# A change to a kernel

A Trainium2 kernel in raw Bass. Each change is traced through the code before it is run; then its result is given, and at the end why.

## The inputs

From the reference program:

~~~python
D_MODEL = 1024
BATCH = 1
SEQ = 128
DEPTH = 2
DEC_BATCH = 1
DEC_SEQ = 256
PAST_LEN = 128
GRID_W = 64
EPS = 1e-6
NEG_INF = -1e30
CONV_W = 5
CHUNK = 64
SSD_HEADS = 4
SSD_HEAD_DIM = 64
SSD_WIDTH = SSD_HEADS * SSD_HEAD_DIM
SSD_GROUPS = 2
SSD_STATE = 64
SSD_CONV_CH = SSD_WIDTH + 2 * SSD_GROUPS * SSD_STATE
SSD_COLS = SSD_WIDTH + SSD_CONV_CH + 2 * SSD_HEADS
GDN_HEADS = 4
GDN_HEAD_DIM = 64
GDN_WIDTH = GDN_HEADS * GDN_HEAD_DIM
GDN_COLS = 4 * GDN_WIDTH + 4 * GDN_HEADS
FNET_GROUPS = 4
FNET_GROUP_DIM = 64
FNET_WIDTH = FNET_GROUPS * FNET_GROUP_DIM
FNET_COLS = FNET_WIDTH
ATT_HEADS = 4
ATT_KV_HEADS = 2
ATT_REP = ATT_HEADS // ATT_KV_HEADS
ATT_HEAD_DIM = 64
ATT_WIDTH = ATT_HEADS * ATT_HEAD_DIM
ATT_COLS = ATT_WIDTH + 2 * ATT_KV_HEADS * ATT_HEAD_DIM
WINDOW = 128
ABLOCK = 128
ROPE_THETA = 10000.0
MIX_WIDTH = SSD_WIDTH + GDN_WIDTH + FNET_WIDTH + ATT_WIDTH
IN_COLS = SSD_COLS + GDN_COLS + FNET_COLS + ATT_COLS
PEER_HEADS = 8
PEER_NKEYS = 128
~~~

The reference program's inputs, by name, type and shape:

~~~text
x_prompt: float32 [1, 128, 1024]
x_sample: float32 [1, 256, 1024]
cache_k: float32 [1, 2, 128, 2, 64]
cache_v: float32 [1, 2, 128, 2, 64]
state_ssd: float32 [1, 2, 2, 4, 64, 64]
state_gdn: float32 [1, 2, 2, 4, 64, 64]
c: float32 [1, 1024]
c_ctx: float32 [1024]
w_mod: float32 [2, 1024, 6144]
b_mod: float32 [2, 6144]
norm1_w: float32 [2, 1024]
norm2_w: float32 [2, 1024]
w_in: float32 [2, 1024, 2584]
w_out: float32 [2, 1024, 1024]
ssd_conv_w: float32 [2, 5, 512]
ssd_conv_b: float32 [2, 512]
ssd_A_log: float32 [2, 2, 4]
ssd_dt_bias: float32 [2, 2, 4]
ssd_D: float32 [2, 4]
ssd_norm_w: float32 [2, 256]
gdn_conv_w: float32 [2, 5, 768]
gdn_conv_b: float32 [2, 768]
gdn_A_log: float32 [2, 2, 4]
gdn_dt_bias: float32 [2, 2, 4]
gdn_norm_w: float32 [2, 64]
q_norm_w: float32 [2, 64]
k_norm_w: float32 [2, 64]
att_sink: float32 [2, 4]
peer_w_q: float32 [2, 1024, 2048]
peer_keys: float32 [2, 8, 2, 128, 128]
peer_u: float32 [2, 16384, 1024]
peer_v: float32 [2, 16384, 1024]
~~~

## The kernel

This version passes the check below. Parts that the changes do not touch are left out, as marked.

~~~python
from contextlib import ExitStack
import numpy as np
import concourse.bass as bass
from concourse import mybir
F32 = mybir.dt.float32
U32 = mybir.dt.uint32
ALU = mybir.AluOpType
ACT = mybir.ActivationFunctionType
AX_X = mybir.AxisListType.X
P = 128
D = 1024
DC = D // P
DEPTH = 2
EPS = 1e-6
NEG = -1e30
IN_COLS = 2584
HEADS = 4
HD = 64
CONV_W = 5
LEVELS = 7
PH = 8
TOPK = 16
NKEYS = 128
SLOTS = PH * TOPK
GRID_W = 64
ROPE_THETA = 10000.0
Z0, XBC0, DT0, QKV0, GATE0, AB0, FN0, ATT0 = 0, 256, 768, 776, 1544, 1800, 1816, 2072
GROUP_TILES = [[0], [1, 2]]
UNITS = [(0, 0), (1, 0), (0, 1), (1, 1)]
HB = 4
STEP = 2 * HB
RING = 12
STEPS = SLOTS // STEP
FIRST_CONSTS = 2 * P + 8
CELLS = [(0, 1, 16, 0), (1, 4, 8, 16), (4, 8, 4, 40), (8, 16, 2, 56)]
NCELLS = 72
GROUPS = 4
LANES = P // GROUPS
WCOLS = 4
WCOL_WIDTH = STEP * LANES + LANES
WB = 256
WRING = 2
def seq_tiles(u):
    first = [0, 1, 3, 4][u]
    return [(first + i, t) for i, t in enumerate(GROUP_TILES[UNITS[u][0]])]
def constants():
# ... lines 47 to 53 left out
    lv = []
# ... lines 55 to 83 left out
    parts["iota16"] = np.tile(np.arange(16), (P, 1))
    parts["cell_rows"] = np.tile([at + width * r for a0, a1, width, at in CELLS for r in range(a1 - a0)], (P, 1))
# ... lines 86 to 90 left out
FRONT = [("conv", 4), ("conv", 5), ("tok", 0), ("conv", 6), ("conv", 7), ("tok", 1), ("conv", 0), ("conv", 1), ("l2", 0), ("tok", 2),
         ("conv", 2), ("conv", 3), ("conv", 8), ("conv", 9), ("tok", 3), ("turn", 0), ("fnet", 10), ("fnet", 11), ("turn", 1)]
CONV_ORDER = [j for kind, j in FRONT if kind == "conv"]
CONV_BEFORE = {j: CONV_ORDER[n - 2] for n, j in enumerate(CONV_ORDER) if n >= 2}
SAMPLE_WEAVE = {
# ... lines 96 to 99 left out
FIRST_WEAVE = {
    "intra0": ({k: 1 for k in range(10)}, 1), "scan": ({6: 1, 7: 2}, 2), "fnet": ({}, 1), "attp": ({0: 2}, 1),
    "att0": ({0: 1, 1: 1, 2: 1}, 1), "out": ({3: 4}, 0), "query": ({0: 4}, 8), "topk0": ({}, 0)}
PROMPT_WEAVE = {
# ... lines 104 to 127 left out
def stages_of(u):
    return [k for k, _ in mix_points(u) if isinstance(k, str)]
# ... lines 130 to 177 left out
SHARED = {
# ... lines 179 to 189 left out
    "act_scalars": ["exp_neg", "sums_copied", "decays", "qk_squares", "l2_read", "xB_copied", "kv_copied"],
    "act_chunk": ["x0_ready", "dec_ready", "p_copied", "u_copied", "wt_copied"],
    "act_scan": ["ssd_out", "gdn_out", "h_loaded", "ms_roots"],
    "act_mix": ["xcs_copied", "fnet_copied", "att_roots", "qkT_copied", "kcT_copied", "probs_ready", "sink_ready",
# ... lines 194 to 204 left out
SEMAPHORE_OF = {m: s for s, ms in SHARED.items() for m in ms}
def build(nc, a, outs, seen):
    noted, counts = {}, {}
    _, CW, _ = constants()
# ... lines 209 to 214 left out
    with ExitStack() as ctx:
        def sb(name, shape, dt=F32):
            return ctx.enter_context(nc.sbuf_tensor("sb_" + name, shape, dt))
        sems = {}
        def sem(name):
            if name not in sems:
                sems[name] = ctx.enter_context(nc.semaphore(name))
            return sems[name]
        def tick(name, key=0, by=1):
            s = SEMAPHORE_OF.get(name, name)
            counts[s] = counts.get(s, 0) + by
            noted[name, key] = counts[s]
            return sem(s), by
        def done(name, key=0):
            return sem(SEMAPHORE_OF.get(name, name)), seen[name, key] if seen else 1
        def stepper(name):
            def step():
                return tick(name)
            def stepped():
                return sem(name), counts[name]
            return step, stepped
# ... lines 236 to 239 left out
        def con(name, i=0, n=None):
            o, w = CW[name]
            n = w if n is None else n
            return cst[:, o + i * n:o + i * n + n]
        lvl = sb("lvl", [P, 2, LEVELS, P], mybir.dt.uint8)
        ident, ones = con("ident"), con("ones")
        xT = sb("xT", [P, DC, 3 * P])
# ... lines 247 to 307 left out
        c15 = sb("c15", [P, 1], U32)
        hexp = topk[:, 736:864].rearrange("p (a b) -> p a b", b=64)
        idxrow = topk[:, 864:1120].rearrange("p (a b) -> p a b", b=SLOTS)
        pb = ctx.enter_context(nc.psum_tensor("pb", [P, 6, 512], F32))
        pv = ctx.enter_context(nc.psum_tensor("pv", [P, 2, 512], F32))
        PRM = {"A": (0, 16), "bias": (16, 16), "D": (32, 4), "sink": (36, 4), "qn": (40, 64), "kn": (104, 64),
               "gn": (168, 64), "sn": (232, 256)}
        def pr(name):
            o, n = PRM[name]
            return prm[:, o:o + n]
        def bc1(ap, n):
            return ap.unsqueeze(1).to_broadcast((ap.shape[0], n) + tuple(ap.shape[1:]))
        def bc2(ap, n):
            return ap.unsqueeze(len(ap.shape)).to_broadcast(tuple(ap.shape) + (n,))
        def dims(u):
            g, l = UNITS[u]
            nt = len(GROUP_TILES[g])
            return g, l, nt, nt * P, g * P
        def heads_by_parity(ap):
            return ap.rearrange("p (pair par) n -> p par pair n", par=2)
        def big_at(o, *shape):
            n = int(np.prod(shape))
            v = big[:, o:o + n]
            if len(shape) == 2:
                return v.rearrange("p (a b) -> p a b", b=shape[1])
            if len(shape) == 3:
                return v.rearrange("p (a b c) -> p a b c", b=shape[1], c=shape[2])
            return v
        rows_in = [sem(f"rows_in{j}") for j in range(RING)]
        rows_used = [sem(f"rows_used{j}") for j in range(RING)]
        wcol_ready = sem("wcol_ready")
        def token(s):
            return s % GROUPS * LANES + s // GROUPS
        def rows_before(phase):
            return phase * SLOTS
        def landed(r):
            return rows_in[r % RING], 16 * (r // RING + 1)
        def used(r):
            return rows_used[r % RING], r // RING + 1
        def h2_of(t):
            return h2[:, max(t - 1, 0), :]
        def engine_schedule(items, stages):
            ran = [0]
            def gap(u, *point):
                point = point[0] if len(point) == 1 else point
                while ran[0] < upto[u, point]:
                    it = side[ran[0]]
                    ran[0] += 1
                    items.get(it[0], lambda *x: None)(*it[1:])
            def run():
                for it in sched:
                    if it[0] == "mix":
                        stages.get(it[1], lambda u: None)(it[2])
                        gap(it[2], it[1])
                    elif it[0] == "drain":
                        gap(it[1], "drain")
                    else:
                        items.get(it[0], lambda *x: None)(*it[1:])
            return gap, run
        def modps(l, k0, k1):
            o = WB + 48 * l
            return pv[:, k0 % 2, o + 16 * (k0 // 2):o + 16 * ((k1 + 1) // 2)]
        def modacc(k):
            return pv[:, k % 2, 0:WB]
        def mod_before(l, k, by):
            n = 6 * l + k - by
            return (n // 6, n % 6) if n >= 0 else None
        block = ctx.enter_context(nc.Block())
        NBLOCKS = 2 * 24 + 4 * (10 + 4 + 8)
        FIRST = 2 * 24 + (10 + 4 + 8)
        BORROWED = RING * D // (DC * WB)
        def block_slot(b):
            return b % (WRING + BORROWED) if b < FIRST else (b - FIRST) % WRING
        def block_buffer(b):
            k = block_slot(b)
            if k < WRING:
                return wring[:, k]
            rows = RING // BORROWED
            return ring[:, rows * (k - WRING):rows * (k - WRING) + rows, :].rearrange("p a b -> p (a b)") \
                .rearrange("p (c n) -> p c n", n=WB)
        def block_before(b):
            same = [x for x in range(b) if block_slot(x) == block_slot(b)]
            return same[-1] if same else None
        @block.sync
        def _(sp):
            for b in range(NBLOCKS):
                if block_before(b) is not None and seen:
                    sp.wait_ge(*done(*seen["last use of block", block_before(b)]))
                name, l, k = seen["block", b] if seen else ("w_mod", 0, 0)
                sp.dma_start(block_buffer(b).rearrange("p c n -> p (c n)"), a[name + "_blocks"][l, k]) \
                    .then_inc(*tick(f"wblock_in{block_slot(b)}", b, 16))
        @block.gpsimd
        def _(pool):
            def l_of(q):
                return 0 if q < 3 else 1
            def item_rows(kind, q, t):
# ... lines 404 to 408 left out
                for s in range(SLOTS):
# ... lines 410 to 413 left out
                    pool.indirect_dma_start(ring[:, j, :], None, a["tab_" + kind][l_of(q)],
                                            bass.IndirectOffsetOnAxis(ap=of, axis=0)).then_inc(rows_in[j], 16)
            if seen:
                pool.wait_ge(*done(*seen["last use of block", FIRST - 1]))
# ... lines 418 to 421 left out
        def _(pe):
            held = {}
            nblk = [0]
            def take(banks, until):
                for b in banks:
                    if b in held:
                        pe.wait_ge(*done(*held[b]))
                    held[b] = until
            def mm(out, lhsT, rhs, start=True, stop=True):
                return nc.tensor.matmul(out, lhsT, rhs, start=start, stop=stop)
            def tr(out, in_):
                return nc.tensor.transpose(out, in_, ident[0:in_.shape[0], 0:in_.shape[0]])
            def next_block(name, l, k):
                b = nblk[0]
                noted["block", b] = (name, l, k)
                pe.wait_ge(*done(f"wblock_in{block_slot(b)}", b))
                nblk[0] += 1
                return b, block_buffer(b)
            def release_block(b, name, key):
                noted["last use of block", b] = (name, key)
            def item_const():
                pe.wait_ge(*done("small_in_first"))
                pe.wait_ge(*done("init"))
                pe.wait_ge(*done("c_silu"))
            unfolded = []
            def fold():
                l, k = unfolded.pop()
                pe.wait_ge(*done("modrow_copied", (l, k)))
                for half in range(2):
                    dst = modps(l, k, k + 1).rearrange("p (g h c) -> p g h c", h=2, c=2)[:, :, half, :]
                    last = mm(dst, modrow[k % 2][:, half * P:half * P + P], con("fold").rearrange("p (g c) -> p g c", c=2))
                last.then_inc(*tick("mod_full", (l, k)))
# ... lines 454 to 475 left out
            def transpose_rows(src, nk, banks, full, until, key):
                for k in range(nk):
                    take([banks[k]], (until, (key, k)))
                    for i in range(4):
                        last = tr(pb[:, banks[k], i * P:i * P + P], src[:, (4 * k + i) * P:(4 * k + i + 1) * P])
                    last.then_inc(*tick(full, (key, k)))
            def sum_squares(u, which):
                g, l, nt, NC, c0 = dims(u)
                pe.wait_ge(*done("squares", (u, which)))
                take([0], ("rms_read", (u, which)))
                for c in range(DC):
                    last = mm(pb[:, 0, 0:NC], ones, big_at(0, DC, NC)[:, c, :], start=c == 0, stop=c == DC - 1)
                last.then_inc(*tick("rms_full", (u, which)))
            def st_load(u):
                if u == 0:
                    pe.wait_ge(*done("small_in_x", 0))
                    transpose_rows(ycat[:, 0, :], 2, [0, 1], "x_full_", "x_copied_", (0, 0))
            def item_samplerows():
                pe.wait_ge(*done("small_in_xs", 1))
                for i in range(2):
                    transpose_rows(h2[:, i, :], 2, [2 + 2 * i, 3 + 2 * i], "x_full_", "x_copied_", (1, i))
            def st_norm1(u):
                gap(u, "norm1", 0)
            def raw_columns(u):
                g, l, nt, NC, c0 = dims(u)
                pe.wait_ge(*done("small_in_layer", l))
                for i in range(nt):
                    take([i], ("raw_copied", (u, i)))
                    for c in range(DC):
                        last = mm(pb[:, i, 0:24], hT[:, c, i * P:i * P + P], wsm[:, c, :], start=c == 0, stop=c == DC - 1)
                    last.then_inc(*tick("raw_full", (u, i)))
            def sums(u):
# ... lines 508 to 518 left out
                last.then_inc(*tick("sums_full", u))
            def turn(u, bank, js, full, until):
                g, l, nt, NC, c0 = dims(u)
                for i in range(nt):
                    take([bank], (until, (u, i)))
                    for n, j in enumerate(js):
                        last = tr(pb[:, bank, n * P:n * P + P], cv[:, j, i * P:i * P + P])
                    last.then_inc(*tick(full, (u, i)))
            def st_proj(u):
# ... lines 528 to 531 left out
                for point, (kind, k) in enumerate(FRONT):
# ... lines 533 to 550 left out
                    elif kind == "tok":
                        b, w = next_block("w_in", l, 6 + k)
                        for i in range(nt):
                            bank = 2 + tiles % 4
                            tiles += 1
                            take([bank], ("tokcols_copied", (u, k, i)))
                            for c in range(DC):
                                last = mm(pb[:, bank, 0:WB], hT[:, c, i * P:i * P + P], w[:, c, :],
                                          start=c == 0, stop=c == DC - 1)
                            last.then_inc(*tick("tokcols_full", (u, k, i)))
# ... lines 561 to 577 left out
            def hpos(h):
                return (h % 2) * 2 + h // 2
            def st_intra(u, i):
# ... lines 581 to 596 left out
                for base, qk in ((0, 6), (2, 4)):
                    take([base, base + 1], ("kk_read" if base == 0 else "qk_read", (u, i)))
                    for h in range(HEADS):
                        s = slice(64 * (h % 2), 64 * (h % 2) + 64)
                        last = mm(pb[:, base + h % 2, h // 2 * P:h // 2 * P + P], cv[s, 6 + h // 2, t0], cv[s, qk + h // 2, t0])
                    last.then_inc(*tick("kk_full" if base == 0 else "qk_full", (u, i)))
                gap(u, f"intra{i}", 1)
                for d in range(2):
                    pe.wait_ge(*done("beta_diag", (u, i, d)))
                    take([4 + d], ("n_ready", (u, i, d)))
                    mm(pb[:, 4 + d, :], ones, big_at(4096 + 512 * d, 512)).then_inc(*tick("beta_full", (u, i, d)))
                pe.wait_ge(*done("cb_read", (u, i)))
                take([0], ("y_read", (u, i)))
                for h in range(HEADS):
                    for d in range(2):
                        last = mm(pb[:, 0, h * HD:h * HD + HD], big_at(2048 + 512 * d, 4, P)[:, h, :],
                                  big_at(3072 + 256 * d, 4, HD)[:, h, :], start=d == 0, stop=d == 1)
                last.then_inc(*tick("y_full", (u, i)))
                gap(u, f"intra{i}", 2)
                for d in range(2):
                    pe.wait_ge(*done("xt_ready", (u, i, d, 0)))
                    take([2 + d], ("x0_ready", (u, i, d, 0)))
                    for n in range(4):
                        last = tr(pb[:, 2 + d, n * P:n * P + P], big_at(2048 + 512 * d, 4, P)[:, n, :])
                    last.then_inc(*tick("x_full", (u, i, d, 0)))
                def inner(d, lv):
                    pe.wait_ge(*done("x_ready" if lv > 1 else "x0_ready", (u, i, d, lv - 1)))
                    take([d], ("p_copied", (u, i, d, lv)))
                    for n in range(4):
                        last = mm(pb[:, d, n * P:n * P + P], big_at(512 * d, 4, P)[:, n, :], big_at(1024 + 512 * d, 4, P)[:, n, :])
                    last.then_inc(*tick("p_full", (u, i, d, lv)))
                def outer(d, lv):
                    pe.wait_ge(*done("p_copied", (u, i, d, lv)))
                    pe.wait_ge(*done("xt_ready", (u, i, d, lv - 1)))
                    if lv < LEVELS - 1:
                        take([2 + d], ("x_ready", (u, i, d, lv)))
                        for n in range(4):
                            last = mm(pb[:, 2 + d, n * P:n * P + P], big_at(2048 + 512 * d, 4, P)[:, n, :],
                                      big_at(3072 + 512 * d, 4, P)[:, n, :])
                        last.then_inc(*tick("x_full", (u, i, d, lv)))
                    take([4 + d], ("xt_ready", (u, i, d, lv)))
                    for n in range(4):
                        last = mm(pb[:, 4 + d, n * P:n * P + P], big_at(3072 + 512 * d, 4, P)[:, n, :],
                                  big_at(2048 + 512 * d, 4, P)[:, n, :])
                    last.then_inc(*tick("xt_full", (u, i, d, lv)))
                for lv in range(1, LEVELS):
                    inner(0, lv)
                    if lv == 1:
                        inner(1, lv)
                    else:
                        outer(1, lv - 1)
                    outer(0, lv)
                    if lv > 1:
                        inner(1, lv)
                    gap(u, f"intra{i}", 2 + lv)
                outer(1, LEVELS - 1)
                pe.wait_ge(*done("xt_ready", (u, i, 1, LEVELS - 1)))
                pe.wait_ge(*done("rhs_ready", (u, i)))
                take([0], ("u_copied", (u, i)))
                for d in range(2):
                    for h in range(HEADS):
                        last = mm(pb[:, 0, d * 256 + h * HD:d * 256 + h * HD + HD],
                                  big_at(2048 + 512 * d, 4, P)[:, hpos(h), :], big_at(4096 + 256 * d, 4, HD)[:, h, :])
                last.then_inc(*tick("u_full", (u, i)))
                if g:
                    take([1], ("wt_copied", (u, i)))
                    for d in range(2):
                        for h in range(HEADS):
                            s = slice(64 * (h % 2), 64 * (h % 2) + 64)
                            o = d * 256 + h // 2 * P
                            last = mm(pb[s, 1, o:o + P], big_at(4608 + 256 * d, 4, HD)[:, h, :],
                                      big_at(2048 + 512 * d, 4, P)[:, hpos(h), :])
# ... lines 669 to 817 left out
            def scores(u, k):
                g, l, nt, NC, c0 = dims(u)
                pe.wait_ge(*done("q_copied", (u, 4 * k + 3)))
                if k == 0:
                    pe.wait_ge(*done("small_in_keys", l))
                for i in range(nt):
                    bank = 2 * (k % 2) + i
                    take([bank], ("s_copied", (u, i, k)))
                    for n in range(4):
                        last = mm(pb[:, bank, n * P:n * P + P], big_at(0, 16, NC)[:, 4 * k + n, i * P:i * P + P],
                                  keysT[:, 4 * k + n, :])
                    last.then_inc(*tick("s_full", (u, i, k)))
# ... lines 830 to 854 left out
            def item_gelu(q, t):
                pe.wait_ge(*done("w_ready", q))
                take([2], ("wT_copied", q))
                tr(pb[:, 2, 0:P], dots[:, t, :]).then_inc(*tick("wT_full", q))
# ... lines 859 to 882 left out
            def item_end(u, q, t):
                for k in range(2):
                    pe.wait_ge(*done("v_summed", (q, k)))
                    take([k], ("x_added2", (q, k)))
                    for c in range(4):
                        last = tr(pb[:, k, c * P:c * P + P], accv[:, c * P:c * P + P])
                    last.then_inc(*tick("acc_full", (q, k)))
            def item_final():
                pe.wait_ge(*done("x_added2", (5, 1)))
                for t in range(3):
                    for k in range(2):
                        n = 2 * t + k
                        take([n], ("x_out_copied", (t, k)))
                        for c in range(4):
                            last = tr(pb[:, n, c * P:c * P + P], xT[:, 4 * k + c, t * P:t * P + P])
                        last.then_inc(*tick("x_out_full", (t, k)))
            def st_topk(u, i):
                q = seq_tiles(u)[i][0]
                gap(u, f"topk{i}", 0)
                pe.wait_ge(*done("idx_rows", u))
                take([4], ("idxT_copied", q))
                tr(pb[:, 4, 0:P], idxrow[:, i, :]).then_inc(*tick("idxT_full", q))
# ... lines 905 to 913 left out
        def _(act):
            step, stepped = stepper("act_step")
            def fn(out, in_, f=ACT.Copy, **kw):
                return nc.scalar.activation(out, in_, f, **kw)
            def small(dst, src, name, key):
                act.dma_start(dst, src).then_inc(*tick("small_in_" + name, key, 16))
            def item_const():
                small(cT[:, :, :].rearrange("p g c -> p (g c)"), a["cT"], "cT", 0)
                small(cst[:, 0:FIRST_CONSTS], a["cst"][:, 0:FIRST_CONSTS], "first", 0)
                small(ycat[:, 0, :], a["x_prompt"][0], "x", 0)
                small(lay[:, :], a["layer"][0], "layer", 0)
                small(colT[:, :, :], a["cols"].rearrange("l p n -> p l n"), "cols", 0)
                act.wait_ge(*done("small_in_cT", 0))
                act.wait_ge(*done("init"))
                fn(cpad[:, :, 0:2], cT[:, :, :].rearrange("p g c -> p c g"), ACT.Silu).then_inc(*tick("c_silu"))
            def item_layer(l):
                if l:
                    act.wait_ge(*done("mix_done", 2 * l - 1))
                    small(lay[:, :], a["layer"][l], "layer", l)
                    small(keysT[:, :, :].rearrange("p a b -> p (a b)"), a["keysT"][l], "keys", l)
            def later_loads():
                small(lvl[:, :, :, :].rearrange("p a b c -> p (a b c)"), a["lvl"], "lvl", 0)
                for i in range(2):
                    small(h2[:, i, :], a["x_sample"][0, i * P:i * P + P, :], "xs", i)
                small(keysT[:, :, :].rearrange("p a b -> p (a b)"), a["keysT"][0], "keys", 0)
# ... lines 939 to 951 left out
            def item_modquad(l, k, part):
                if part < 3:
                    return
                act.wait_ge(*done("modacc_full", (l, k)))
                if mod_before(l, k, 2):
                    act.wait_ge(*done("mod_full", mod_before(l, k, 2)))
                fn(modrow[k % 2], modacc(k)).then_inc(*tick("modrow_copied", (l, k)))
                if (l, k) == (0, 0):
                    small(cst[:, FIRST_CONSTS:], a["cst"][:, FIRST_CONSTS:], "cst", 0)
# ... lines 961 to 979 left out
            def norm(u, which):
                g, l, nt, NC, c0 = dims(u)
                gap(u, "query" if which else "norm1", 0)
                act.wait_ge(*done("h_normed", (u, which)))
                act.wait_ge(*done("modA_ready", (l, which)))
                sh = 24 * which
                for c in range(DC):
                    last = fn(hT[:, c, 0:NC], hT[:, c, 0:NC], ACT.Identity, scale=modA[:, l, which, c, g:g + 1],
                              bias=modT[:, l, sh + c, g:g + 1])
                last.then_inc(*tick("h_ready", (u, which)))
            def st_load(u):
                g, l, nt, NC, c0 = dims(u)
                if u > 1:
                    act.wait_ge(*done("mix_done", u - 1))
                if u == 0:
                    columns_of_x(0, 0, 0)
            def columns_of_x(u, i, bank):
                t = GROUP_TILES[UNITS[u][0]][i]
                for k in range(2):
                    act.wait_ge(*done("x_full_", ((u, i), k)))
                    fn(xT[:, 4 * k:4 * k + 4, t * P:t * P + P], pb[:, bank + k, :].rearrange("p (a b) -> p a b", b=P)) \
                        .then_inc(*tick("x_copied_", ((u, i), k)))
            def item_samplerows():
                for i in range(2):
                    columns_of_x(1, i, 2 + 2 * i)
# ... lines 1005 to 1020 left out
                def silu(j):
                    act.wait_ge(*done("conv_done", (u, j)))
                    fn(cv[:, j, 0:NC], big_at(3072 + 256 * (j % 2), NC), ACT.Silu, bias=convT[:, j, 5:6]) \
                        .then_inc(*tick("silu_done", (u, j)))
                    if j == 7:
                        act.wait_ge(*done("silu_done", (u, 7)))
                        fn(big_at(0, 4, NC), cv[:, 4:8, 0:NC], ACT.Square).then_inc(*tick("qk_squares", u))
# ... lines 1028 to 1063 left out
                        act.wait_ge(*done("l2_full", u))
                        fn(big_at(2048, NC), pb[:, 0, 0:NC], ACT.Sqrt, bias=epsc[:, 0:1]).then_inc(*tick("l2_read", u))
                    elif k == 0:
                        for i in range(nt):
                            act.wait_ge(*done("xB_full", (u, i)))
                            fn(tok[:, i, 0:384], pb[:, 4, 0:384]).then_inc(*tick("xB_copied", (u, i)))
                    else:
                        for i in range(nt):
                            act.wait_ge(*done("kv_full", (u, i)))
                            fn(tok[:, i, 384:896], pb[:, 5, :]).then_inc(*tick("kv_copied", (u, i)))
                    gap(u, "proj", point)
            def st_intra(u, i):
                g, l, nt, NC, c0 = dims(u)
                gap(u, f"intra{i}", 0)
                for d in range(2):
                    act.wait_ge(*done("rows_full", (u, i, d)))
                    for m in range(2):
                        for h in range(4):
                            c = m * 8 + d * 4 + h
                            last = fn(dec[:, d, m * 4 + h, :], pb[:, 2 * d + m, h * P:h * P + P], ACT.Exp, bias=sca[:, 10, i, c:c + 1])
                    last.then_inc(*tick("dec_ready", (u, i, d)))
                gap(u, f"intra{i}", 2)
                for d in range(2):
                    act.wait_ge(*done("x_full", (u, i, d, 0)))
                    fn(big_at(1024 + 512 * d, 512), pb[:, 2 + d, :]).then_inc(*tick("x0_ready", (u, i, d, 0)))
                for lv in range(1, LEVELS):
                    for d in range(2):
                        act.wait_ge(*done("p_full", (u, i, d, lv)))
                        fn(big_at(3072 + 512 * d, 512), pb[:, d, :]).then_inc(*tick("p_copied", (u, i, d, lv)))
                    gap(u, f"intra{i}", 2 + lv)
                act.wait_ge(*done("u_full", (u, i)))
                fn(sol[:, i, :, :], pb[:, 0, :].rearrange("p (a b) -> p a b", b=256)).then_inc(*tick("u_copied", (u, i)))
                if g:
                    act.wait_ge(*done("wt_full", (u, i)))
                    fn(solW[:, i, :], pb[:, 1, :]).then_inc(*tick("wt_copied", (u, i)))
            def st_scan(u):
                g, l, nt, NC, c0 = dims(u)
                if g == 0:
                    if u:
                        act.wait_ge(*done("mix_done", u - 1))
                    act.wait_ge(*done("ssd_state_full", u))
                    fn(stn[:, :], pb[:, 0, 0:256]).then_inc(*tick("ssd_out", u))
                    act.wait_ge(*done("ssd_out", u))
                    for d in range(2):
                        for r in range(4):
                            gr, rr = r // 2, r % 2
                            act.dma_start(outs["ssd"][0, l, d, r], stn[64 * rr:64 * rr + 64, d * P + gr * 64:d * P + gr * 64 + 64]) \
                                .then_inc(*tick("out_ssd", (u, d, r), 16))
                    act.wait_ge(*done("gdn_state_full", u))
                    for par in range(2):
                        s = slice(64 * par, 64 * par + 64)
                        last = fn(sgd[s, :, :, :].rearrange("p d a v -> p (d a) v"),
                                  pb[s, 1, :].rearrange("p (b v) -> p b v", b=4)[:, :, par * 64:par * 64 + 64])
                    last.then_inc(*tick("gdn_out", u))
                    act.wait_ge(*done("gdn_out", u))
                    for d in range(2):
                        for h in range(4):
# ... lines 1121 to 1130 left out
            def st_fnet(u):
                g, l, nt, NC, c0 = dims(u)
                act.wait_ge(*done("rhs_ready", (u, nt - 1)))
                for i in range(nt):
                    for ct in range(2):
                        act.wait_ge(*done("xcs_full", (u, i, ct)))
                        fn(big_at(i * 512 + ct * 256, 256), pb[:, ct + 2 * i, 0:256]) \
                            .then_inc(*tick("xcs_copied", (u, i, ct)))
                for t in range(nt):
                    act.wait_ge(*done("fnet_full", (u, t)))
                    fn(ycat[:, t, 512:768], pb[:, 4 + t, 0:256]).then_inc(*tick("fnet_copied", (u, t)))
# ... lines 1142 to 1175 left out
            def st_out(u):
                g, l, nt, NC, c0 = dims(u)
                for i in range(nt):
                    for k in range(2):
                        act.wait_ge(*done("y_full_T", ((u, i), k)))
                        fn(hT[:, 4 * k:4 * k + 4, i * P:i * P + P], pb[:, 2 * i + k, :].rearrange("p (a b) -> p a b", b=P)) \
                            .then_inc(*tick("yT_copied", ((u, i), k)))
# ... lines 1183 to 1186 left out
                def rows_back(i):
                    t = GROUP_TILES[g][i]
                    for k in range(2):
                        act.wait_ge(*done("h2_full", (u, i, k)))
                        fn(h2_of(t)[:, 512 * k:512 * k + 512], pb[:, 2 * i + k, :]).then_inc(*tick("h2_copied", (u, i, k)))
                def scores(k):
                    for i in range(nt):
                        act.wait_ge(*done("s_full", (u, i, k)))
                        dst = cv[:, 0:8, :].rearrange("p a b -> p (a b)") if i else dec[:, :, :, :].rearrange("p a b c -> p (a b c)")
                        fn(dst[:, 512 * k:512 * k + 512], pb[:, 2 * (k % 2) + i, :]).then_inc(*tick("s_copied", (u, i, k)))
# ... lines 1197 to 1205 left out
            def st_topk(u, i):
                gap(u, f"topk{i}", 0)
                act.wait_ge(*done("best_shifted", (u, i)))
                t = GROUP_TILES[UNITS[u][0]][i]
                fn(gatew[:, t, :], gatew[:, t, :], ACT.Exp).then_inc(*tick("gate_exp", (u, i)))
            def fill_wcol(nv, c):
                dst = wcol[:, c % WCOLS, LANES - 1:LANES - 1 + STEP * LANES].rearrange("p (m g x) -> p m g x", g=GROUPS, x=LANES)
                src = wT[:, :].rearrange("p (g m) -> p m g", g=GROUPS)
                fn(dst[:, :, :, 0], src[:, 2 * c:2 * c + 2, :]).then_inc(wcol_ready, 1)
            def item_gelu(q, t):
                nv = v_before["v", q]
                act.wait_ge(*used(rows_before(phase_of["u", q]) + SLOTS - 1))
                fn(dots[:, t, :], dots[:, t, :], ACT.Gelu).then_inc(*tick("gelu_done", q))
                act.wait_ge(*done("wT_full", q))
                fn(wT[:, :], pb[:, 2, 0:P]).then_inc(*tick("wT_copied", q))
                act.wait_ge(*done("wT_copied", q))
                if q:
                    act.wait_ge(*used(rows_before(phase_of["v", q - 1]) + SLOTS - 1))
                for c in range(2):
                    fill_wcol(nv, c)
            def item_v(q, t, i0, i1, halves):
                nv, n = v_before["v", q], rows_before(phase_of["v", q])
                for i in range(i0, i1):
                    if 0 in halves and i + 2 < STEPS:
                        if i >= 2:
                            act.wait_ge(*used(n + (i - 1) * STEP - 1))
                        fill_wcol(nv, i + 2)
            def item_final():
                for t in range(3):
                    for k in range(2):
                        act.wait_ge(*done("x_out_full", (t, k)))
                        fn(ring[:, t, 512 * k:512 * k + 512], pb[:, 2 * t + k, :]).then_inc(*tick("x_out_copied", (t, k)))
                    act.wait_ge(*done("x_out_copied", (t, 1)))
                    dst = outs["yp"][0] if t == 0 else outs["ys"][0, (t - 1) * P:t * P, :]
                    act.dma_start(dst, ring[:, t, :]).then_inc(*tick("out_y", t, 16))
                for name in ("out_y", "out_ssd", "out_gdn", "out_k", "out_v"):
                    act.wait_ge(sem(name), counts[name])
            stages = {"load": st_load, "norm0": lambda u: squares(u, 0), "norm1": lambda u: norm(u, 0), "proj": st_proj,
                      "intra0": lambda u: st_intra(u, 0), "intra1": lambda u: st_intra(u, 1), "scan": st_scan,
                      "fnet": st_fnet, "attp": st_attp, "att0": lambda u: st_att(u, 0), "att1": lambda u: st_att(u, 1),
                      "out": st_out, "query": st_query, "topk0": lambda u: st_topk(u, 0), "topk1": lambda u: st_topk(u, 1),
                      }
            gap, run = engine_schedule({"const": item_const, "layer": item_layer, "modquad": item_modquad,
                                        "samplerows": item_samplerows, "gelu": item_gelu, "v": item_v,
                                        "final": item_final}, stages)
            run()
        @block.vector
        def _(dve):
            step, stepped = stepper("dve_step")
            tt, ts, stt = dve.tensor_tensor, dve.tensor_scalar, dve.scalar_tensor_tensor
            def item_const():
                dve.memset(cinP[:, :, :], 0.0)
                dve.memset(cinS[:, :, :], 0.0)
                dve.memset(wcol[:, :, :], 0.0)
                dve.memset(c15[:, :], 15)
                dve.memset(epsc[:, :], EPS).then_inc(*tick("init"))
            def item_modsum(l, which):
                dve.wait_ge(*done("small_in_cols"))
                dve.wait_ge(*done("mod_full", (l, 5 if which or l else 1)))
                k0, k1 = (2, 6) if which else (0, 2)
                for b in range(2):
                    j = slice(8 * k0, 8 * k1)
                    last = tt(modT[:, l, j, :].rearrange("p (m b x) c -> p b m x c", b=2, x=8)[:, b],
                              modps(l, k0 + b, k1 - 1 + b).rearrange("p (m x c) -> p m x c", x=8, c=2),
                              bc2(colT[:, l, j].rearrange("p (m b x) -> p b m x", b=2, x=8)[:, b], 2), ALU.add)
                last.then_inc(*tick("mod_copied", (l, which)))
                dve.wait_ge(*done("mod_copied", (l, which)))
                stt(modA[:, l, which, :, :], modT[:, l, 8 + 24 * which:16 + 24 * which, :], 1.0,
                    bc2(colT[:, l, 48 + 8 * which:56 + 8 * which], 2), ALU.add, ALU.mult).then_inc(*tick("modA_ready", (l, which)))
            def norm(u, which):
                g, l, nt, NC, c0 = dims(u)
                if which or u > 1:
                    gap(u, "query" if which else "norm1", 0)
                dve.wait_ge(*done("rms_read", (u, which)))
                r = big_at(2048, NC)
                dve.reciprocal(r, r).then_inc(*step())
                dve.wait_ge(*stepped())
                tt(hT[:, :, 0:NC], xT[:, :, c0:c0 + NC], bc1(r, DC), ALU.mult).then_inc(*tick("h_normed", (u, which)))
                if not which and u < 2:
                    gap(u, "norm1", 0)
            def st_proj(u):
                g, l, nt, NC, c0 = dims(u)
                cin = cinS if g else cinP
# ... lines 1289 to 1319 left out
            def softplus(u):
# ... lines 1321 to 1323 left out
                s = lambda k, n=16: sca[:, k, 0:nt, 0:n]
                tt(s(0), raw[:, 0:nt, 0:16], bc1(pr("bias"), nt), ALU.add).then_inc(*step())
                dve.wait_ge(*stepped())
                stt(s(1), s(0), -1.0, s(0), ALU.mult, ALU.min).then_inc(*step())
# ... lines 1328 to 1348 left out
                dve.wait_ge(*stepped())
                stt(lat[:, 0:nt, :], spt[:, 0:nt, :], -1.0, bc1(sca[:, 8, 0, 0:16], nt), ALU.mult, ALU.mult) \
                    .then_inc(*tick("lat_ready", u))
                ts(sca[:, 3, 0:nt, 16:24], sca[:, 2, 0:nt, 16:24], 1.0, None, ALU.add).then_inc(*step())
# ... lines 1353 to 1355 left out
            def st_intra(u, i):
# ... lines 1357 to 1362 left out
                for d in range(2):
                    la = lat[:, i, :].rearrange(four, m=2, d=2)[:, :, d, :]
                    dst = big_at(d * 1024, 1024).rearrange("p (m h j) -> p m h j", m=2, h=4)
                    tt(dst, bc1(bc1(con("tri", d, P), 4), 2), bc2(la, P), ALU.mult) \
                        .then_inc(*tick("summands_ready", (u, i, d)))
                for d in range(2):
                    b = bet[:, i, d * 4:d * 4 + 4].rearrange("p (pair par) -> p par pair", par=2)
                    tt(big_at(4096 + 512 * d, 2, 2, P), bc1(bc1(ident, 2), 2), bc2(b, P), ALU.mult) \
                        .then_inc(*tick("beta_diag", (u, i, d)))
                x4 = tok[:, i, 0:256].rearrange("p (h e) -> p h e", h=4)
# ... lines 1373 to 1401 left out
                              heads_by_parity(dec[:, d, 4:8, :]), ALU.mult)
                last.then_inc(*tick("kk_read", (u, i)))
                dve.wait_ge(*done("kk_read", (u, i)))
                gap(u, f"intra{i}", 2)
                for d in range(2):
                    dve.wait_ge(*done("beta_full", (u, i, d)))
                    stt(big_at(512 * d, 512), pb[:, 4 + d, :], -1.0, big_at(512 * d, 512), ALU.mult, ALU.mult) \
                        .then_inc(*tick("n_ready", (u, i, d)))
                dve.wait_ge(*done("n_ready", (u, i, 1)))
                dve.wait_ge(*done("y_full", (u, i)))
                y4 = ydg[:, i, :].rearrange("p (h e) -> p h e", h=4)
                tt(y4, x4, bc2(pr("D"), HD), ALU.mult).then_inc(*step())
                dve.wait_ge(*stepped())
                tt(ydg[:, i, :], ydg[:, i, :], pb[:, 0, 0:256], ALU.add).then_inc(*tick("y_read", (u, i)))
                for d in range(2):
                    xt = big_at(2048 + 512 * d, 4, P)
                    tt(xt, big_at(512 * d, 4, P), bc1(lvl[:, d, 0, :], 4), ALU.mult).then_inc(*step())
                    dve.wait_ge(*stepped())
                    tt(xt, xt, bc1(ident, 4), ALU.add).then_inc(*tick("xt_ready", (u, i, d, 0)))
                for lv in range(1, LEVELS):
                    if lv == LEVELS - 1:
                        right_sides(u, i)
                    for d in range(2):
                        if d and lv < LEVELS - 1:
                            gap(u, f"intra{i}", 2 + lv)
                        x, xt = big_at(1024 + 512 * d, 4, P), big_at(2048 + 512 * d, 4, P)
                        if lv < LEVELS - 1:
                            dve.wait_ge(*done("x_full", (u, i, d, lv)))
                            dve.copy_predicated(x, bc1(lvl[:, 1 - d, lv, :], 4), pb[:, 2 + d, :].rearrange("p (a b) -> p a b", b=P)) \
                                .then_inc(*tick("x_ready", (u, i, d, lv)))
                        dve.wait_ge(*done("xt_full", (u, i, d, lv)))
                        dve.copy_predicated(xt, bc1(lvl[:, d, lv, :], 4), pb[:, 4 + d, :].rearrange("p (a b) -> p a b", b=P)) \
                            .then_inc(*tick("xt_ready", (u, i, d, lv)))
                gap(u, f"intra{i}", 1 + LEVELS)
                gap(u, f"intra{i}", 9)
                dve.wait_ge(*done("u_copied", (u, i)))
                if g:
                    dve.wait_ge(*done("wt_copied", (u, i)))
            def right_sides(u, i):
                k4 = tok[:, i, 384:640].rearrange("p (h e) -> p h e", h=4)
                v4 = tok[:, i, 640:896].rearrange("p (h e) -> p h e", h=4)
                for d in range(2):
                    b = bet[:, i, d * 4:d * 4 + 4]
                    tt(big_at(4096 + 256 * d, 4, HD), v4, bc2(b, HD), ALU.mult).then_inc(*step())
                    dve.wait_ge(*stepped())
                    tt(big_at(4608 + 256 * d, 4, HD), k4, bc2(b, HD), ALU.mult).then_inc(*step())
                    dve.wait_ge(*stepped())
                    last = tt(big_at(4608 + 256 * d, 4, HD), big_at(4608 + 256 * d, 4, HD),
                              bc2(ege[:, i, 8 + d * 4:12 + d * 4], HD), ALU.mult)
                last.then_inc(*tick("rhs_ready", (u, i)))
            def st_scan(u):
                g, l, nt, NC, c0 = dims(u)
                h4 = "p (h e) -> p h e"
                if g:
                    for turn in range(2):
                        for d in range(2):
                            i = d if turn == 0 else 1 - d
                            k = (u, turn, d)
                            tmp = big_at(1024, 256)
                            gap(u, "scan", 2 * d if turn == 0 else 4 + d)
# ... lines 1462 to 1520 left out
                for i in range(nt):
                    for m, src in enumerate((ydg, og)):
# ... lines 1523 to 1529 left out
                        else:
                            tt(s4, s4, bc1(pr("gn"), 4), ALU.mult).then_inc(*step())
                            dve.wait_ge(*stepped())
                            tt(y, src[:, i, :], zs[:, i, 1, :], ALU.mult).then_inc(*step())
                            dve.wait_ge(*stepped())
            def st_attp(u):
# ... lines 1536 to 1549 left out
                for i in range(nt):
# ... lines 1551 to 1556 left out
                    q_out = dst[:, 0:256].rearrange("p (r g e) -> p g r e", r=2, g=2)
                    tt(q_out, q_in, bc1(bc1(pr("qn"), 2), 2), ALU.mult).then_inc(*step())
                    dve.wait_ge(*stepped())
                    last = tt(dst[:, 256:384].rearrange("p (h e) -> p h e", h=2), tmp[:, 4:6, :], bc1(pr("kn"), 2), ALU.mult)
                    if g:
                        last.then_inc(*step())
# ... lines 1563 to 1566 left out
                        tn = big_at(2048, 384).rearrange("p (h a e) -> p h a e", h=6, a=2)
                        tt(tc, x, bc1(bc1(rope[:, i, 0, :], 2), 6), ALU.mult).then_inc(*step())
                        dve.wait_ge(*stepped())
                        tt(tn, x, bc1(bc1(rope[:, i, 1, :], 2), 6), ALU.mult).then_inc(*step())
                        dve.wait_ge(*stepped())
                        tt(x[:, :, 0, :], tc[:, :, 0, :], tn[:, :, 1, :], ALU.subtract).then_inc(*step())
# ... lines 1573 to 1575 left out
            def st_att(u, i):
# ... lines 1577 to 1580 left out
                if g:
                    tt(s[:, :, 0:256], pb[:, 0:4, 0:256], bc1(con("wmask", i, 256), 4), ALU.add)
                    dve.tensor_copy(s[:, :, 256:384], pb[:, 0:4, 256:384]).then_inc(*tick("scores_read", (u, i)))
                else:
# ... lines 1585 to 1603 left out
            def st_out(u):
                g, l, nt, NC, c0 = dims(u)
                for j in range(8):
                    gap(u, "out", j)
                    dve.wait_ge(*done("out_full", (u, j)))
                    x = xT[:, j, c0:c0 + NC]
                    stt(x, pb[:, 4 + j % 2, 0:NC], modT[:, l, 16 + j, g:g + 1], x, ALU.mult, ALU.add) \
                        .then_inc(*tick("x_added", (u, j)))
# ... lines 1612 to 1639 left out
            def quarter(u, k):
# ... lines 1641 to 1666 left out
                for s in range(2):
# ... lines 1668 to 1672 left out
                    for z, m in halves:
                        last = tt(eq[:, :, z, 0:m], bc2(at[:, :, z], m), bc1(bc1(mark[:, 0:m], 8), nh), pick)
                    last.then_inc(*step())
                    dve.wait_ge(*stepped())
# ... lines 1677 to 1683 left out
                    dve.wait_ge(*stepped())
                two = hexp[:, :, 0:n].rearrange("p s (i h) -> p s i h", i=nt)
                last = stt(idxrow[:, 0:nt, 32 * k:32 * k + 32], two[:, 0], float(NKEYS), two[:, 1], ALU.mult, ALU.add)
                last.then_inc(*(tick("idx_rows", u) if k == 3 else step()))
            def st_topk(u, i):
# ... lines 1689 to 1734 left out
            def item_gelu(q, t):
                dve.wait_ge(*done("gelu_done", q))
                tt(dots[:, t, :], dots[:, t, :], gatew[:, t, :], ALU.mult).then_inc(*tick("w_ready", q))
# ... lines 1738 to 1760 left out
IN_BLOCKS = (XBC0, XBC0 + 256, QKV0, QKV0 + 256, QKV0 + 512, FN0, Z0, GATE0, ATT0, ATT0 + 256)
def in_blocks(w, starts, width):
    cols = np.stack([w[:, :, c:c + width] for c in starts], 1)
    l, k = cols.shape[:2]
    return np.ascontiguousarray(cols.reshape(l, k, DC, P, width).transpose(0, 1, 3, 2, 4).reshape(l, k, P, DC * width))
INPUTS = ["x_prompt", "x_sample", "cache_k", "cache_v", "state_ssd", "state_gdn"]
TABLES = ["peer_u", "peer_v"]
OUTPUTS = [("yp", (1, 128, D)), ("ys", (1, 256, D)), ("k", (1, DEPTH, 128, 2, HD)), ("v", (1, DEPTH, 128, 2, HD)),
           ("ssd", (1, DEPTH, 2, 4, HD, 64)), ("gdn", (1, DEPTH, 2, 4, HD, HD))]
def kernel(**inputs):
# ... lines 1771 to 1796 left out
    for _ in range(2):
        nc = _bacc.Bacc("TRN2", target_bir_lowering=False, num_devices=1, dynamic_dma_scratch_size=8192)
        a, outs = {}, {}
        for name, x in arrays.items():
            a[name[3:]] = nc.dram_tensor(name, x.shape, mybir.dt.from_np(x.dtype), kind="ExternalInput").ap()
        for n, (key, shape) in enumerate(OUTPUTS):
            outs[key] = nc.dram_tensor(f"out_{n}", shape, F32, kind="ExternalOutput").ap()
# ... lines 1804 to 1809 left out
~~~

## The check

Each version is built for the chip and then run in the instruction-level simulator with its race detector on. The run must end, and the outputs must be finite and agree with the reference within bounds. A version can fail by a data race, a semaphore race, a deadlock, NaN or inf, wrong values, a read of memory that it has not written, or a refusal by the build. The simulator fills memory that was never written with NaN and refuses most reads of bytes that still belong to an earlier tile. The race detector takes semaphore waits and drains, with what follows from them, as order. Queue order serves between TensorE's matmuls and transposes, except in the row-tile case below; on another engine it does not order a compute instruction's write after an earlier compute instruction's read, whatever the distance. It also counts as data races, when nothing orders them, two engines on one PSUM bank and 32-partition quadrant, reads included; two matmuls from different row tiles of one tiling mode into one bank and quadrant; and two Pool instructions in which different Q7 cores both read or both write the same 16 partitions, the cores being counted from each operand's start partition. A wait on an engine's compute instruction covers its earlier compute instructions. Most reads of SBUF or PSUM bytes last written under another tensor's name are refused, padding included.

## Change 1, to the kernel above

~~~diff
--- before.py
+++ after.py
@@ -333,6 +333,10 @@
             if len(shape) == 3:
                 return v.rearrange("p (a b c) -> p a b c", b=shape[1], c=shape[2])
             return v
+        def bit_columns(ap, lv, bit):
+            return ap.rearrange("p n (b two r) -> p n b two r", two=2, r=1 << lv)[:, :, :, bit, :]
+        def halves_of(bank, lv):
+            return bank.rearrange("p (n b r) -> p n b r", n=4, r=1 << lv)
         rows_in = [sem(f"rows_in{j}") for j in range(RING)]
         rows_used = [sem(f"rows_used{j}") for j in range(RING)]
         wcol_ready = sem("wcol_ready")
@@ -622,22 +626,23 @@
                 def inner(d, lv):
                     pe.wait_ge(*done("x_ready" if lv > 1 else "x0_ready", (u, i, d, lv - 1)))
                     take([d], ("p_copied", (u, i, d, lv)))
+                    x = bit_columns(big_at(1024 + 512 * d, 4, P), lv, d)
                     for n in range(4):
-                        last = mm(pb[:, d, n * P:n * P + P], big_at(512 * d, 4, P)[:, n, :], big_at(1024 + 512 * d, 4, P)[:, n, :])
+                        last = mm(halves_of(pb[:, d, 0:256], lv)[:, n], big_at(512 * d, 4, P)[:, n, :], x[:, n])
                     last.then_inc(*tick("p_full", (u, i, d, lv)))
                 def outer(d, lv):
                     pe.wait_ge(*done("p_copied", (u, i, d, lv)))
                     pe.wait_ge(*done("xt_ready", (u, i, d, lv - 1)))
                     if lv < LEVELS - 1:
                         take([2 + d], ("x_ready", (u, i, d, lv)))
+                        p = bit_columns(big_at(3072 + 512 * d, 4, P), lv, d)
                         for n in range(4):
-                            last = mm(pb[:, 2 + d, n * P:n * P + P], big_at(2048 + 512 * d, 4, P)[:, n, :],
-                                      big_at(3072 + 512 * d, 4, P)[:, n, :])
+                            last = mm(halves_of(pb[:, 2 + d, 0:256], lv)[:, n], big_at(2048 + 512 * d, 4, P)[:, n, :], p[:, n])
                         last.then_inc(*tick("x_full", (u, i, d, lv)))
                     take([4 + d], ("xt_ready", (u, i, d, lv)))
+                    xt = bit_columns(big_at(2048 + 512 * d, 4, P), lv, 1 - d)
                     for n in range(4):
-                        last = mm(pb[:, 4 + d, n * P:n * P + P], big_at(3072 + 512 * d, 4, P)[:, n, :],
-                                  big_at(2048 + 512 * d, 4, P)[:, n, :])
+                        last = mm(halves_of(pb[:, 4 + d, 0:256], lv)[:, n], big_at(3072 + 512 * d, 4, P)[:, n, :], xt[:, n])
                     last.then_inc(*tick("xt_full", (u, i, d, lv)))
                 for lv in range(1, LEVELS):
                     inner(0, lv)
@@ -1089,7 +1094,8 @@
                 for lv in range(1, LEVELS):
                     for d in range(2):
                         act.wait_ge(*done("p_full", (u, i, d, lv)))
-                        fn(big_at(3072 + 512 * d, 512), pb[:, d, :]).then_inc(*tick("p_copied", (u, i, d, lv)))
+                        fn(bit_columns(big_at(3072 + 512 * d, 4, P), lv, d), halves_of(pb[:, d, 0:256], lv)) \
+                            .then_inc(*tick("p_copied", (u, i, d, lv)))
                     gap(u, f"intra{i}", 2 + lv)
                 act.wait_ge(*done("u_full", (u, i)))
                 fn(sol[:, i, :, :], pb[:, 0, :].rearrange("p (a b) -> p a b", b=256)).then_inc(*tick("u_copied", (u, i)))
@@ -1257,6 +1263,7 @@
                 dve.memset(cinP[:, :, :], 0.0)
                 dve.memset(cinS[:, :, :], 0.0)
                 dve.memset(wcol[:, :, :], 0.0)
+                dve.memset(big_at(3584, 512), 0.0)
                 dve.memset(c15[:, :], 15)
                 dve.memset(epsc[:, :], EPS).then_inc(*tick("init"))
             def item_modsum(l, which):
@@ -1427,10 +1434,12 @@
                         x, xt = big_at(1024 + 512 * d, 4, P), big_at(2048 + 512 * d, 4, P)
                         if lv < LEVELS - 1:
                             dve.wait_ge(*done("x_full", (u, i, d, lv)))
-                            dve.copy_predicated(x, bc1(lvl[:, 1 - d, lv, :], 4), pb[:, 2 + d, :].rearrange("p (a b) -> p a b", b=P)) \
+                            dve.copy_predicated(bit_columns(x, lv, d), bit_columns(bc1(lvl[:, 1 - d, lv, :], 4), lv, d),
+                                                halves_of(pb[:, 2 + d, 0:256], lv)) \
                                 .then_inc(*tick("x_ready", (u, i, d, lv)))
                         dve.wait_ge(*done("xt_full", (u, i, d, lv)))
-                        dve.copy_predicated(xt, bc1(lvl[:, d, lv, :], 4), pb[:, 4 + d, :].rearrange("p (a b) -> p a b", b=P)) \
+                        dve.copy_predicated(bit_columns(xt, lv, 1 - d), bit_columns(bc1(lvl[:, d, lv, :], 4), lv, 1 - d),
+                                            halves_of(pb[:, 4 + d, 0:256], lv)) \
                             .then_inc(*tick("xt_ready", (u, i, d, lv)))
                 gap(u, f"intra{i}", 1 + LEVELS)
                 gap(u, f"intra{i}", 9)
~~~

### Trace

1. Hunks in order.
 - `bit_columns` views `p n (128)` as `p n b two r` with r = 2^lv and keeps one `bit`. `halves_of` views 256 PSUM columns as `p n b r`, n = 4.
 - `inner`: rhs becomes half the columns of `big` 1024+512d; output is bank d, columns 0:256.
 - `outer`: the x product takes half of p (3072+512d) into bank 2+d, 0:256. The xt product takes half of xt (2048+512d), bit 1-d, into bank 4+d, 0:256. Its lhsT is still all of p.
 - ACT `p_copied`: writes only the bit-d columns of p.
 - `item_const` on DVE: new `memset(big_at(3584, 512), 0.0)` before the `init` tick.
 - DVE: both `copy_predicated` calls take half-column destination, mask and PSUM source.
 No semaphore, wait or `take` changes.

2. Shapes. `big_at(o, 4, P)` is [128,4,128]. At lv = 1, r = 2 and b = 32, so `bit_columns` gives [128,4,32,2]. At lv = 3, r = 8, b = 8. At lv = 6, r = 64, b = 1, giving [128,4,1,64]. Indexing `x[:, n]` leaves [128,b,r], which is 64 elements. `halves_of` splits 256 into n = 4 and b·r = 64, with b = 64/r: 32, 8, 1. Both sides agree at every level. Each matmul writes 64 fp32 columns, inside one 2 KiB bank, and the four cover 0:256 disjointly. Each is its own start/stop group, and the Trainium skill's PSUM page says `first_mm` clears bits rather than data, so earlier results survive.

3. Are the operands legal? The matmul takes a three-dimensional out and rhs already in `fold` (`p g c`). ACT's output has n step 128 and b step 2r, with a packed run of r; its input is PSUM, its output SBUF, both F32. The mask from `bc1(lvl..., 4)` has n at step 0, then b, then r: three free dimensions. DVE already runs three free dimensions in `tt(dst, bc1(bc1(con("tri", d, P), 4), 2), bc2(la, P), ...)`. The rearrange on the broadcast view splits only its last, real dimension. The skill's operand rule, partitions from dim 0, holds, since every later step stays inside the row. PSUM feeds one DVE input, the mask and destination being SBUF. The Trainium skill does not give a dimension limit for the predicated copy specifically; a small build risk remains.

4. Do the chosen bits match the masks? With A = `big_at(512*d)`, xt starts as A masked by `lvl[:, d, 0]` plus identity, and x is its transpose. `inner` forms p = AᵀX. The x update is xtᵀp, and the xt update pᵀxt. `u_full` uses xt as lhsT, so the solve applies X = xtᵀ. In `st_scan`, `i = d if turn == 0 else 1 - d` starts d = 0 at tile 0, so d = 0 is forward and X is lower triangular. An off-diagonal level-lv block of X has row bit 1 and column bit 0, which is d. For xt it has row bit 0 and column bit 1, which is 1-d. For d = 1 both flip. The code takes bit d for x and 1-d for xt. The construction of `lvl` is left out; doubling from adjacent pairs (lv 0) upward over seven levels fits r = 2^lv.

5. Does any kept result use a p column not refreshed? The x product reads only p's bit-d columns, just written. In the xt product, out[m,c] = Σk p[k,m]·xt[k,c]: output row m depends only on column m of p. Kept rows have bit d, as step 4 showed, and those are fresh. Rows of bit 1-d come from stale p and the mask drops them. At lv = 1, d = 0, fresh columns are 0,1,4,5,… and kept rows of xt are the same set. At lv = 6, d = 1, fresh columns are 64..127 and kept rows are 64..127. No stale number enters a kept value.

6. Are the stale columns written, though? PE reads all 512 columns of p as lhsT.
 For d = 0, 3072..3583: the y product reads `big_at(3072 + 256 * d, 4, HD)` for both d, spanning exactly 3072..3583, so they are written under `big` before `inner`.
 For d = 1, 3584..4095: printed early uses of `big` stop at 3583 (conv staging `3072 + 256 * (j % 2)` with NC up to 256) or begin at 4096 (`beta_diag`). Formerly ACT wrote the whole range first. Now at (0,0,1,1) half would be unwritten, but the new memset fills 3584..4095. That closes the read at unit 0. Later the range holds previous p or other `big` contents such as queries in `big_at(0, 16, NC)`.

7. Could a stale value be inf or NaN? Masked scores of -1e30 times moderate xt entries stay below fp32's limit, and the products would fall in discarded rows. What left-out code stores in 3584..4095 for later units cannot be seen; printed uses are ordinary finite data.

8. Is the memset ordered? It precedes `dve.memset(epsc...)` carrying `init`, and a wait on an engine's compute instruction covers its earlier compute instructions. ACT executes `act.wait_ge(*done("init"))` before `c_silu`, and PE waits it in its own `item_const`. So ACT's partial p write and PE's read both follow it. Early squares at unit 0 use `big_at(0, DC, NC)`, columns 0..1023, clear of it.

9. Ordering of stale columns in later units. Suppose another engine wrote 3584..4095. In the passing version ACT overwrote that entire range at lv = 1, an order that was needed then. PE's read follows `p_copied` (u,i,1,1), hence follows the same writers. The waits on that path are unchanged, so no new race opens.

10. The level loop. For lv = 1: `inner(0,1)`, `inner(1,1)`, `outer(0,1)`. For lv = 2: `inner(0,2)`, `outer(1,1)`, `outer(0,2)`, `inner(1,2)`. ACT's write of p(0,2) waits `p_full` (0,2), issued after `outer(0,1)` read p; PE's matmuls complete in program order, as the TensorE page states. ACT's p(1,2) waits `inner(1,2)`, after `outer(1,1)`. DVE's write of x waits `x_full`, later than the `inner` that read x. Its write of xt waits `xt_full`, later than both products using xt. At lv = 6 the x product is skipped on both sides, and `outer(1, 6)` precedes the final `xt_ready` wait.

11. PSUM reuse. `take([d])` until `p_copied`, `take([2 + d])` until `x_ready` and `take([4 + d])` until `xt_ready` still name the readers of those banks, each now reading 0:256 only, which the four matmuls fill. Level 0's transposes and `u_full` still write and read full banks. No bank is read beyond what its group wrote.

12. Weighing. No fault is found. The riskiest new access is PE's read of p columns 3584..4095 at the first level of d = 1, closed by `dve.memset(big_at(3584, 512), 0.0)` ahead of `init`, with the row mask discarding the results. Residual risk lies in the builder's handling of the three-dimensional broadcast mask and in unseen contents of `lvl`. The forecast is a pass.

Verdict before the run: it passes the check (chance of passing: 84 in 100).

### Result

The version passed the check. It also gave the right result on a Trainium2 chip.

## Why change 1 passed

A near version read memory that it had not written, or went out of bounds:

~~~text
RuntimeError: Attempt to read data for sbuf tensor sb_big (id: 43) accessed memory that's partially uninitialized
~~~

From that version to this one:

~~~diff
--- before.py
+++ after.py
@@ -1264,4 +1264,5 @@
                 dve.memset(cinS[:, :, :], 0.0)
                 dve.memset(wcol[:, :, :], 0.0)
+                dve.memset(big_at(3584, 512), 0.0)
                 dve.memset(c15[:, :], 15)
                 dve.memset(epsc[:, :], EPS).then_inc(*tick("init"))
~~~

The easiest place to break is the left operand of the xt product, `big_at(3072 + 512 * d, 4, P)[:, n, :]`. PE still reads all 128 columns of each p block there, while ACT's new copy writes only `bit_columns(big_at(3072 + 512 * d, 4, P), lv, d)`, half of them.

For d = 0 the range 3072 to 3583 has been filled already: the y product reads `big_at(3072 + 256 * d, 4, HD)` over both d, exactly those 512 columns. For d = 1 the range is 3584 to 4095, and no printed line but the new memset fills it before the first `outer(1, 1)`. The line that keeps it right is `dve.memset(big_at(3584, 512), 0.0)`, ahead of the `init` increment that ACT and PE wait on.

The near version lacks only that memset, and its run stopped on `sb_big` being "partially uninitialized". The message does not name the instruction; likely it is `outer(1, 1)` of the first unit. The rule, that a read of unwritten memory fails, comes from the check and the message.

Values hold because out[m, c] takes column m of p: stale columns reach only rows with bit 1-d, which the step 4 reading of `lvl` puts outside the mask. What the near version would do on a chip was not run.

The trace in hindsight. Step 6 decided it: half-written p, full-width lhsT read, d = 0 covered by the y operands, d = 1 covered only by the memset. Step 8 closed the order through `init`. Step 4 rests on a guess at how `lvl` is built, and step 7 on unseen contents of 3584 to 4095 in later units. The pass settles for the simulator that the three-dimensional mask is accepted and that the chosen bits fit `lvl`; the chip run also gave the right result.

To carry over. When a copy is narrowed to the columns that matter, check every later read of that buffer for its full width, the matmul's stationary operand included, and find who first writes the remaining bytes, for each value of the loop index separately.
